# A change to a kernel

A Trainium2 kernel in Tile. Each change is traced through the code before it is run; then its result is given, and at the end why.

## The inputs

From the reference program:

~~~python
D_MODEL = 1024
BATCH = 1
SEQ = 512
DEPTH = 2
N_MIXERS = 2
SSM_GROUP = 16
SSM_GROUPS = D_MODEL // SSM_GROUP
SSM_STATE = 64
CONV_WIDTH = 3
FFN_HIDDEN = ((8 * D_MODEL + 3 * 256 - 1) // (3 * 256)) * 256
N_SSM_LAYERS = (DEPTH + 1) // 2
N_CONV_LAYERS = DEPTH // 2
RMS_EPS = 1e-6
DT_MIN = 1e-3
DT_MAX = 1e-1
N_ATTN_LAYERS = (DEPTH + 1) // 2
N_HGRN_LAYERS = DEPTH // 2
ATTN_HEAD_DIM = 64
ATTN_HEADS = D_MODEL // ATTN_HEAD_DIM
DILATED_PATTERNS = ((128, 1), (512, 4), (2048, 16))
N_GROUPS = len(DILATED_PATTERNS)
ROPE_THETA = 10000.0
HGRN_EXPAND = 128
HGRN_HEADS = D_MODEL // HGRN_EXPAND
HGRN_DK = HGRN_EXPAND
HGRN_DV = D_MODEL // HGRN_HEADS
HGRN_CHUNK = 64
D_FF = 4 * D_MODEL
LN_EPS = 1e-5
DEEPNORM_ALPHA = (2 * DEPTH) ** 0.25
DEEPNORM_BETA = (8 * DEPTH) ** -0.25
F32 = jnp.float32
_drawn_inputs = setup_inputs
def setup_inputs(seed=0):
    out = dict(first_inputs(seed))
    for name, value in second_inputs(seed + 1).items():
        if name != "x":
            out[name + "_2"] = value
    return out
def setup_inputs(seed=0):
    import zlib
    import numpy as np
    out = dict(_drawn_inputs(seed))
    spreads = {}
    factors = {'norm1_g': 4.498,
     'norm2_g': 6.319,
     'b_ada': 2.91,
     'ssm_a_re': 64.0,
     'ssm_a_im': 47.384,
     'ssm_log_step': 55.64,
     'ssm_b_re': 64.0,
     'ssm_b_im': 64.0,
     'ssm_c_re': 64.0,
     'ssm_c_im': 64.0,
     'final_g': 2.819,
     'hgrn_norm_g_2': 24.077,
     'lb_logits_2': 8.0}
    for name, (base, spread) in spreads.items():
        noise = np.random.default_rng([zlib.crc32(name.encode()), seed]).standard_normal(out[name].shape)
        drawn = base * np.exp(spread * noise) if base else spread * noise
        out[name] = __import__('jax').numpy.asarray(drawn.astype(out[name].dtype))
    for name, factor in factors.items():
        out[name] = (out[name] * factor).astype(out[name].dtype)
    return out
~~~

## The kernel

This version passes the check below. Parts that the changes do not touch are left out, as marked.

~~~python
# ... lines 1 to 4 stand in the diff
from concourse import mybir
from concourse._compat import with_exitstack
F32 = mybir.dt.float32
R32 = mybir.dt.float32r
I32 = mybir.dt.int32
AF = mybir.ActivationFunctionType
OP = mybir.AluOpType
PSUM = bass.MemoryType.PSUM
S = 512
D = 1024
KT = 8
RMS_EPS = 1e-6
LN_EPS = 1e-5
MAGIC = 12582912.0
def dap(t, off, pat):
    return bass.AP(tensor=t.tensor, offset=t.offset + off, ap=pat)
def make_consts():
    import numpy as np
    f = np.float32
    ident = np.eye(128, dtype=f)
    p = np.arange(128)
    one = np.ones((128, 1), f)
    ct = {
        "ident": ident,
        "sw": np.roll(ident, 64, axis=1),
        "sws": np.roll(ident, 64, axis=1) * np.where(p < 64, -1.0, 1.0).astype(f)[:, None],
        "sg": np.where(p < 64, -1.0, 1.0).astype(f)[:, None],
        "gs": np.where(p < 64, 1.0, -1.0).astype(f)[:, None],
        "hpi": one * f(math.pi / 2),
        "cm": one * (np.arange(64) != 0).astype(f)[None],
        "ci": one * np.arange(64, dtype=f)[None],
# ... lines 36 to 44 left out
    ct["m1"] = np.concatenate([prev, cur], 1)
    ct["m23"] = np.concatenate([cur, p3], 1)
# ... lines 47 to 51 left out
    ct["rst"] = one * (np.arange(512) % 64 != 0).astype(f)[None]
    offs, cols, o = {}, [], 0
    for k, v in ct.items():
        offs[k] = (o, v.shape[1])
        cols.append(v)
        o += v.shape[1]
    return np.ascontiguousarray(np.concatenate(cols, 1).astype(f)), offs
def make_rope():
    import numpy as np
# ... lines 61 to 63 left out
    ang = np.arange(S, dtype=f)[None, :] * inv[:, None]
# ... lines 65 to 69 left out
ROPE_ARR = make_rope()
VROWS0 = [("c", 8), ("norm1_g", 16), ("b_ada", 96)]
VROWS1 = [("norm2_g", 16), ("final_g", 8), ("conv_w", 24), ("hgrn_norm_g_2", 8), ("lb_logits_2", 16)]
VROWS2 = [("ln_mix_g_2", 16), ("ln_mix_b_2", 16), ("ln_ffn_g_2", 16), ("ln_ffn_b_2", 16)]
@with_exitstack
def body(ctx, tc, a, out, dbg=None, stop=None):
    nc = tc.nc
    V, A, P, T = nc.vector, nc.scalar, nc.gpsimd, nc.tensor
    const = ctx.enter_context(tc.tile_pool(name="const", bufs=1))
    act_p = ctx.enter_context(tc.tile_pool(name="act", bufs=1))
    raw_p = ctx.enter_context(tc.tile_pool(name="raw", bufs=3))
# ... lines 81 to 83 left out
    def psum(**cfg):
        es = stack()
        pool = es.enter_context(tc.tile_pool(name="ps_" + "_".join(cfg), bufs=1, space=PSUM, reuse_waits="tile"))
        for k, v in cfg.items():
            pools[k] = (pool, v)
        return es
    def pst(tag, shape=(128, 512)):
        pool, n = pools[tag]
        return pool.tile(list(shape), F32, name="ps_" + tag, tag="ps_" + tag, bufs=n)
    cmap = {}
    def load_consts(pool, first, last, eng=nc.scalar, **kw):
        o0 = CONST_OFF[first][0]
        o1 = sum(CONST_OFF[last])
# ... lines 97 to 101 left out
    def C(n):
        return cmap[n]
    xT = act_p.tile([128, KT, S], F32, name="xT")
    hhi = hlo = None
# ... lines 106 to 120 left out
    for i, nm in enumerate(("ssm_a_re", "ssm_a_im")):
# ... lines 122 to 130 left out
    for i, nm in enumerate(("ssm_b_re", "ssm_b_im")):
# ... lines 132 to 134 left out
        for nm, r in rows:
            eng.dma_start(rt[o:o + r, :], dap(a[nm], 0, [[128, r], [1, 128]]))
            o += r
    def rows_to_cols(rt, rows, i, tag="t"):
        n = sum(r for _, r in rows)
        pt = pst(tag)
# ... lines 141 to 144 left out
        for nm, r in rows:
# ... lines 146 to 148 left out
    for i, nm in enumerate(("ssm_c_re", "ssm_c_im")):
        nc.gpsimd.dma_start(crow[:, :, i, :], dap(a[nm], 0, [[64, 128], [64 * 128, 8], [1, 64]]))
    nc.gpsimd.dma_start(drow, dap(a["ssm_d"], 0, [[0, 128], [16, 64], [1, 16]]))
    ident = C("ident")
# ... lines 153 to 157 left out
    def load_x():
        for i, xt in enumerate(xtok):
            for j in range(2):
                pt = pst("x" if j else "t")
# ... lines 162 to 164 left out
    def load_raw(W, k0, nk, c0, ncol, M):
        raw = raw_p.tile([128, nk, ncol], F32, name="raw", tag="raw")
        nc.sync.dma_start(raw, dap(W, k0 * 128 * M + c0, [[M, 128], [128 * M, nk], [1, ncol]]))
        return raw
    mods = const.tile([128, 2, 48], F32, name="mods")
    def ada_pe(layer, m0, m1):
        for b in range(m0 // 2, m1 // 2):
            raw = raw_p.tile([128, 8, 256], F32, name="raw", tag="raw")
# ... lines 173 to 178 left out
            pt = pst("x")
# ... lines 180 to 185 left out
        for _ in range(n):
            if fillers:
                fillers.pop(0)()
    def ada_dve(layer, m0, m1):
        def one(b):
            def go():
                raw = raw_p.tile([128, 8, 256], F32, name="raw", tag="raw")
                nc.sync.dma_start(raw, dap(a["w_ada"], layer * D * 6 * D + b * 256, [[6 * D, 128], [128 * 6 * D, 8], [1, 256]]))
                acc = tm.tile([128, 256], F32, name="ada_acc", tag="ada_acc")
                V.tensor_scalar(acc, raw[:, 0, :], c_act[:, 0:1], None, op0=OP.mult)
                for k in range(1, 8):
                    V.scalar_tensor_tensor(acc, raw[:, k, :], c_act[:, k:k + 1], acc, op0=OP.mult, op1=OP.add)
                pt = pst("st")
                for s in range(2):
                    T.matmul(pt[:, s:s + 1], acc[:, s * 128:(s + 1) * 128], ones[:, 0:1], start=True, stop=True)
                o = layer * 48 + 2 * b
                V.tensor_tensor(mods[:, layer, 2 * b:2 * b + 2], pt[:, 0:2], VC["b_ada"][:, o:o + 2], op=OP.add)
            return go
        fillers.extend(one(b) for b in range(m0 // 2, m1 // 2))
# ... lines 205 to 211 left out
    def rstd_bc(ssum, ts, eps, inv=None, tag="st"):
        t0, n = ts
        nt = n // 128
        pt = pst(tag)
# ... lines 216 to 224 left out
        V.tensor_tensor(t, r, r, op=OP.mult)
        V.scalar_tensor_tensor(t, t, -0.5, v, op0=OP.mult, op1=OP.mult)
        V.scalar_tensor_tensor(r, t, 1.5, r, op0=OP.add, op1=OP.mult)
# ... lines 228 to 231 left out
    def accum_sq(ssum, m, ts, src):
        t0, n = ts
        dst = ssum[:, t0:t0 + n]
# ... lines 235 to 240 left out
    def split(hi, lo, src):
        A.copy(hi, src)
        V.tensor_tensor(lo, src, hi.bitcast(F32), op=OP.subtract)
# ... lines 244 to 248 left out
    def s5():
        rows_to_cols(vrow0, VROWS0, 0)
        A.activation(c_act, VC["c"], AF.Silu)
        def tiny(nm, n=64, pool=p1):
            return pool.tile([128, n], F32, name=nm)
        pt = pst("t")
# ... lines 255 to 300 left out
        A.activation(cs, ab, AF.Sin, scale=-1.0, bias=C("hpi"))
# ... lines 302 to 339 left out
        def swap(dst, src, eng=V):
# ... lines 341 to 368 left out
        V.tensor_scalar(th8, th, 8.0, None, op0=OP.mult)
# ... lines 370 to 409 left out
        def out_tables(f):
            g = slice(8 * f, 8 * f + 8)
            ft = pp.tile([128, 8, 8, 16], F32, name="ft", bufs=2)
            for i in range(2):
# ... lines 414 to 416 left out
                P.tensor_tensor(fi, c1[:, gs, None, :].to_broadcast([128, 4, 8, 16]), bc(pre_, slice(1, 9), gs), op=OP.mult)
                P.tensor_tensor(ft2, c2[:, gs, None, :].to_broadcast([128, 4, 8, 16]), bc(pim_, slice(1, 9), gs), op=OP.mult)
# ... lines 419 to 427 left out
        ssum = p1.tile([128, S], F32, name="w1t", tag="w1t", bufs=1)
        for k in range(KT):
            accum_sq(ssum, k, (0, S), xT[:, k, :])
        rb = rstd_bc(ssum, (0, S), RMS_EPS, tag="t")
        rbs = pp.tile([128, S], F32, name="rbs")
        A.copy(rbs, rb)
        ph1.close()
        psB.close()
        psC = psum(sD=1, sE=1, sF=1)
        hp_ = ctx.enter_context(tc.tile_pool(name="hh", bufs=1, side="right", reuse_waits="tile"))
        nonlocal hhi, hlo
        hhi = hp_.tile([128, KT, S], R32, name="hhi")
        hlo = hp_.tile([128, KT, S], R32, name="hlo")
        ps2 = pre.enter_context(tc.tile_pool(name="pre2", bufs=2, reuse_waits="tile"))
        def fg(x):
            return x.rearrange("p g c -> p (g c)")
        def rot(dst, src, sr, cr, op):
            rb_ = ps2.tile([128, 8, 64], F32, name="rb", bufs=1)
            tt(rb_, src, sr)
            q = pst("sB", (128, 8, 64))
            T.matmul(fg(q), C("sws"), fg(rb_), start=True, stop=True)
            tt(dst, src, cr)
            tt(dst, dst, q, op)
        def slab(f):
            g = slice(8 * f, 8 * f + 8)
# ... lines 453 to 455 left out
            A.activation(hf, hf, AF.Identity, bias=mod(0, 0)[:, f:f + 1])
            hc = ps2.tile([64, 8, 8, 16], F32, name="hc", bufs=1)
            for j in range(2):
                p = pst("sF" if j else "sA", (64, 4, 8, 16))
                for i in range(4):
                    T.transpose(p[:, i].rearrange("p g h -> p (g h)"), h[:, :, 7 - (4 * j + i)], ident)
                A.copy(hc[:, :, 4 * j:4 * j + 4, :].rearrange("p g l h -> p l g h"), p)
            ang, rn = (ps2.tile([128, 8, 64], F32, name=nm, bufs=1) for nm in ("ang", "rn"))
            sr, cr = (ps2.tile([128, 8, 64], F32, name=nm) for nm in ("sr", "cr"))
            tt(ang, w8[:, g][:, :, None].to_broadcast([128, 8, 64]), C("ci")[:, None, :].to_broadcast([128, 8, 64]))
            V.tensor_scalar(rn, ang, MAGIC, None, op0=OP.add)
            V.scalar_tensor_tensor(ang, rn, -MAGIC, ang, op0=OP.add, op1=OP.subtract)
            A.activation(sr, ang, AF.Sin, scale=-6.2831845)
            A.activation(rn, ang, AF.Abs)
            A.activation(cr, rn, AF.Sin, scale=-6.2831845, bias=C("hpi"))
            d0 = ps2.tile([128, 8, 64], F32, name="d0", bufs=1)
            P.tensor_tensor(d0, r8[:, g][:, :, None].to_broadcast([128, 8, 64]),
                            C("cm")[:, None, :].to_broadcast([128, 8, 64]), op=OP.mult)
            p = pst("sE", (128, 8, 64))
            for i in range(8):
                T.transpose(p[:, i, :], hc[:, i].rearrange("p l h -> p (l h)"), ident[0:64, 0:64])
            U = ps2.tile([128, 8, 64], F32, name="U", bufs=3)
            A.copy(U, p)
            yield
            p = pst("sB", (128, 8, 64))
# ... lines 481 to 487 left out
            rot(sp[:, :, 1:65], v, sr, cr, OP.subtract)
            yield
            ft = Ft[f]
            Y = ps2.tile([64, 8, 8, 16], F32, name="Y", bufs=1)
            for j in range(2):
                p = pst("sC", (64, 4, 8, 16))
                for i in range(4):
                    gi = 4 * j + i
                    T.matmul(p[:, i], U[:, gi, :], TT[:, :, 8 * f + gi, :], start=True, stop=False)
                    T.matmul(p[:, i], sp[:, gi, 0:64], ft[:, gi], start=False, stop=True)
                A.copy(Y[:, :, 4 * j:4 * j + 4, :].rearrange("p l g h -> p g l h"), p)
            p = pst("sD", (128, 8, 64))
            for l in range(8):
                T.transpose(p[:, l, :], Y[:, l].rearrange("p g h -> p (g h)"), ident[0:64, 0:64])
            y = ps2.tile([128, S], F32, name="y", bufs=1)
            A.activation(y.rearrange("p (c l) -> p l c", l=8), p, AF.Gelu_apprx_tanh)
            split(hhi[:, f, :], hlo[:, f, :], y)
            if f + 2 < 8:
                out_tables(f + 2)
            if stop == "s5":
                nc.sync.dma_start(dbg[:, f, :], y)
            yield
        pipeline([slab(f) for f in range(8)], 3)
        return psC
    psC = s5()
    psC.close()
# ... lines 514 to 520 stand in the diff
    if stop == "s5":
        return
    sm = ctx.enter_context(tc.tile_pool(name="sm", bufs=2, reuse_waits="tile"))
    wsp = ctx.enter_context(tc.tile_pool(name="wsp", bufs=3, reuse_waits="tile"))
    mixs = stack()
# ... lines 526 to 534 stand in the diff
        for k in range(0, nk, st):
            sl = slice(k, min(nk, k + st))
# ... lines 537 to 542 stand in the diff
        ps = pst("mm")
        cs = slice(sub * 128, sub * 128 + 128)
        for k in range(nk):
            h, l = xh[:, kx + k, t0:t0 + n], xl[:, kx + k, t0:t0 + n]
            T.matmul(ps[:, 0:n], hi[:, k, cs], h, start=(k == 0), stop=False)
            T.matmul(ps[:, 0:n], hi[:, k, cs], l, start=False, stop=False)
            T.matmul(ps[:, 0:n], lo[:, k, cs], h, start=False, stop=(k == nk - 1))
        return ps[:, 0:n]
    def run(blocks, xh, xl, kx, nk, k0=0, first=0, halves=HALF):
        if first:
            ld = [load(W, M, k0, nk, c0) for W, M, c0, _ in blocks[:first]]
            for ts in halves:
                for (W, M, c0, cb), w in zip(blocks[:first], ld):
                    for s in range(2):
                        cb(s, mm(w, s, xh, xl, kx, nk, ts), ts)
        for W, M, c0, cb in blocks[first:]:
            w = load(W, M, k0, nk, c0)
            pump()
            for s in range(2):
                cb(s, mm(w, s, xh, xl, kx, nk, FULL[0]), FULL[0])
    def chunks(nkt):
        sizes = [6] * ((nkt - 4) // 6)
        while sum(sizes) < nkt:
            sizes.append(4)
        assert sum(sizes) == nkt
        return [(sum(sizes[:i]), n) for i, n in enumerate(sizes)]
    def out_gemm(W, off, src, nkt, upd, done, feed=None):
        ch = chunks(nkt)
        W = dap(W, off, [[1, 1]])
        nch = len(ch)
        def part(c):
            k0, nk = ch[c]
            xh, xl, kx = src(c)
            last = c == nch - 1
            if not last:
                for b in range(4):
                    w = load(W, D, k0, nk, b * 256)
                    for s in range(2):
                        upd(2 * b + s, mm(w, s, xh, xl, kx, nk, FULL[0]), FULL[0], c, last)
            else:
                ld = [load(W, D, k0, nk, b * 512, 512) for b in range(2)]
                for ts in HALF:
                    for m in range(8):
                        upd(m, mm(ld[m // 4], m % 4, xh, xl, kx, nk, ts), ts, c, last)
                    done(ts)
        return ch, part
    def upd_gate(gcol, ssum):
        def upd(m, ps, ts, c, last):
            t0, n = ts
            x = xT[:, m, t0:t0 + n]
            V.scalar_tensor_tensor(x, ps, gcol[:, m:m + 1], x, op0=OP.mult, op1=OP.add)
            if last:
                accum_sq(ssum, m, ts, x)
        return upd
    def rms_to_h(gcol, shcol, ssum, ts, eps=RMS_EPS):
        t0, n = ts
        sl = slice(t0, t0 + n)
        rb = rstd_bc(ssum, ts, eps)
        for k in range(KT):
            t = sm.tile([128, n], F32, name="nt", tag="nt")
            V.scalar_tensor_tensor(t, xT[:, k, sl], gcol[:, k:k + 1], rb, op0=OP.mult, op1=OP.mult)
            A.activation(hhi[:, k, sl], t, AF.Identity, bias=shcol[:, k:k + 1])
            V.scalar_tensor_tensor(hlo[:, k, sl], t, shcol[:, k:k + 1], hhi[:, k, sl].bitcast(F32),
                                   op0=OP.add, op1=OP.subtract)
    def dump(nm):
        if stop == nm:
# ... lines 609 to 611 left out
    def ffn(w_in, w_in_off, w_out, w_out_off, F, gated, upd, done):
        Min = 2 * F if gated else F
        Wi = dap(w_in, w_in_off, [[1, 1]])
        hid = {}
        ch, part = out_gemm(w_out, w_out_off, lambda c: (hid[c][0], hid[c][1], 0), F // 128, upd, done)
        def up(c, first):
            k0, nk = ch[c]
            hi = hid_p.tile([128, 6, S], R32, name="hidh", tag="hidh")
            lo = hid_p.tile([128, 6, S], R32, name="hidl", tag="hidl")
            hid[c] = (hi, lo)
            blocks = []
            b = 0
            while b < nk:
                nb = min(2, nk - b)
                if gated:
# ... lines 627 to 631 left out
                    def cb_u(s, ps, ts, sil=sil, b=b):
                        sl = slice(ts[0], ts[0] + ts[1])
                        t = sil.pop((s, ts))
                        V.tensor_tensor(t, t, ps, op=OP.mult)
                        split(hi[:, b + s, sl], lo[:, b + s, sl], t)
                    blocks.append(((k0 + b) * 128, nb, cb_g))
                    blocks.append((F + (k0 + b) * 128, nb, cb_u))
                else:
                    def cb(s, ps, ts, b=b):
                        sl = slice(ts[0], ts[0] + ts[1])
# ... lines 642 to 648 left out
            ld = [load(Wi, Min, 0, 8, c0, nb * 128) for c0, nb, _ in blocks[:nf]]
# ... lines 650 to 677 left out
    def mix_add(m, ts, t):
        t0, n = ts
# ... lines 680 to 709 left out
    hid_p = tm = main.enter_context(tc.tile_pool(name="hid", bufs=2, reuse_waits="tile"))
    for ts in HALF:
# ... lines 712 to 722 left out
    def conv_blocks(Wc):
        st = {}
        def cb_c(s, ps, ts):
            t = tm.tile([128, ts[1]], F32, name="silu", tag="silu", bufs=4)
            A.copy(t, ps)
            st["c", s, ts] = t
        def mk_v(b):
            def cb_v(s, ps, ts):
                if (b, s) not in st:
                    cv = cv_p.tile([128, 2 + S], F32, name="cv", bufs=3)
                    V.memset(cv[:, 0:2], 0.0)
                    st[b, s] = cv
                V.tensor_tensor(st[b, s][:, 2 + ts[0]:2 + ts[0] + ts[1]], st.pop(("c", s, ts)), ps, op=OP.mult)
            return cb_v
        def mk_b(b):
            def cb_b(s, ps, ts):
                m = 2 * b + s
                if m % 4 == 0:
                    hid[m // 4] = tuple(hid_p.tile([128, 6, S], R32, name=n, tag=n) for n in ("hidh", "hidl"))
                hi, lo = hid[m // 4]
                cv = st.pop((b, s))
                t = cv_p.tile([128, S], F32, name="cvt")
                A.activation(t, cv[:, 2:2 + S], AF.Identity, scale=cw[:, 16 + m:17 + m])
                V.scalar_tensor_tensor(t, cv[:, 1:1 + S], cw[:, 8 + m:9 + m], t, op0=OP.mult, op1=OP.add)
                V.scalar_tensor_tensor(t, cv[:, 0:S], cw[:, m:m + 1], t, op0=OP.mult, op1=OP.add)
                V.tensor_tensor(t, t, ps, op=OP.mult)
                split(hi[:, m % 4, :], lo[:, m % 4, :], t)
            return cb_b
        bl = []
        for b in range(4):
            bl += [(Wc, 3 * D, D + b * 256, cb_c), (Wc, 3 * D, 2 * D + b * 256, mk_v(b)), (Wc, 3 * D, b * 256, mk_b(b))]
        return bl
    run(conv_blocks(dap(a["conv_w_in"], 0, [[1, 1]])), hhi, hlo, 0, 8, first=2)
    pump(len(fillers))
    ch, part = out_gemm(a["conv_w_out"], 0, lambda c: (hid[c][0], hid[c][1], 0), 8, upd_gate(mod(1, 2), ss2),
                        lambda ts: rms_to_h(gain[1, 4], mod(1, 3), ss2, ts))
    for c in range(2):
        part(c)
# ... lines 761 to 763 left out
    def final_rms(ts):
        t0, n = ts
        sl = slice(t0, t0 + n)
        rb = rstd_bc(ss3, ts, RMS_EPS)
        for k in range(KT):
            V.scalar_tensor_tensor(xT[:, k, sl], xT[:, k, sl], VC["final_g"][:, k:k + 1], rb, op0=OP.mult, op1=OP.mult)
            split(hhi[:, k, sl], hlo[:, k, sl], xT[:, k, sl])
    ffn(a["w_ffn_in"], D * 2 * FH, a["w_ffn_out"], FH * D, FH, True, upd_gate(mod(1, 5), ss3), final_rms)
    main.close()
# ... lines 773 to 775 left out
    def upd_deep(zsum, ncall):
        cnt = {}
        def upd(m, ps, ts, c, last):
            t0, n = ts
            sl = slice(t0, t0 + n)
            x = xT[:, m, sl]
# ... lines 782 to 785 left out
            if last:
                if m == 0:
                    V.tensor_copy(zsum[:, sl], x)
                else:
                    V.tensor_tensor(zsum[:, sl], zsum[:, sl], x, op=OP.add)
        return upd
    def layer_norm(gcol, bcol, zsum, ssq, ts, to_h=True):
        t0, n = ts
        sl = slice(t0, t0 + n)
        nt = n // 128
        pt = pst("st")
        for j in range(nt):
            T.matmul(pt[:, j:j + 1], zsum[:, t0 + j * 128:t0 + (j + 1) * 128], inv_d, start=True, stop=True)
        mu = sm.tile([128, 4], F32, name="ln_mu", tag="ln_mu")
        V.tensor_copy(mu[:, 0:nt], pt[:, 0:nt])
        mb = pst("st")
        for j in range(nt):
            T.matmul(mb[:, j * 128:(j + 1) * 128], mu[:, j:j + 1].to_broadcast([128, 128]), ident, start=True, stop=True)
        for k in range(KT):
            V.tensor_tensor(xT[:, k, sl], xT[:, k, sl], mb[:, 0:n], op=OP.subtract)
            accum_sq(ssq, k, ts, xT[:, k, sl])
        rb = rstd_bc(ssq, ts, LN_EPS)
        for k in range(KT):
            x = xT[:, k, sl]
            V.scalar_tensor_tensor(x, x, gcol[:, k:k + 1], rb, op0=OP.mult, op1=OP.mult)
            if to_h:
                A.activation(hhi[:, k, sl], x, AF.Identity, bias=bcol[:, k:k + 1])
                V.scalar_tensor_tensor(hlo[:, k, sl], x, bcol[:, k:k + 1], hhi[:, k, sl].bitcast(F32),
                                       op0=OP.add, op1=OP.subtract)
            A.activation(x, x, AF.Identity, bias=bcol[:, k:k + 1])
    def vcol(nm, layer):
        return VC[nm][:, 8 * layer:8 * layer + 8]
    at = stack()
    ap_ = at.enter_context(tc.tile_pool(name="at", bufs=2, reuse_waits="tile"))
    load_consts(ap_, "m1", "selB", bufs=1)
    rope = ap_.tile([128, 2, S], F32, name="rope", bufs=1)
    nc.scalar.dma_start(rope, a["rope"])
    DA = 3 * 3 * D
    Wa = dap(a["attn_w_in_2"], 0, [[1, 1]])
    zs, zq = new_ssum(), new_ssum()
    upd_a = upd_deep(zs, 4)
# ... lines 827 to 944 stand in the diff
            V.tensor_tensor(e2, mst2[:, :, :, 0], mx, op=OP.subtract)
            A.activation(e1, e1, AF.Exp, scale=0.125)
            A.activation(e2, e2, AF.Exp, scale=0.125)
            V.tensor_tensor(z, e1, pm[:, :, :, 1], op=OP.mult)
            V.tensor_tensor(f2, e2, mst2[:, :, :, 1], op=OP.mult)
            V.tensor_tensor(z, z, f2, op=OP.add)
# ... lines 951 to 959 stand in the diff
            f1 = sm8("jf1")
            V.tensor_copy(f1, pf)
# ... lines 962 to 996 stand in the diff
    m2 = stack()
    hid_p = tm = m2.enter_context(tc.tile_pool(name="hid2", bufs=2, reuse_waits="tile"))
    FF = a["ffn_w_up_2"].shape[2]
    zs, zq = new_ssum(), new_ssum()
    ffn(a["ffn_w_up_2"], 0, a["ffn_w_down_2"], 0, FF, False, upd_deep(zs, 0),
        lambda ts, zs=zs, zq=zq: layer_norm(vcol("ln_ffn_g_2", 0), vcol("ln_ffn_b_2", 0), zs, zq, ts))
    if dump("ffnb0"):
        return
    m2.close()
    hg = stack()
    hp = hg.enter_context(tc.tile_pool(name="hg", bufs=2, reuse_waits="tile"))
    hid_p = hg.enter_context(tc.tile_pool(name="hid3", bufs=1, reuse_waits="tile"))
    Wh = dap(a["hgrn_w_in_2"], 0, [[1, 1]])
    lbc = const.tile([128, 8], F32, name="lbc")
    olb = const.tile([128, 8], F32, name="olb")
    lt = VC["lb_logits_2"]
    lm = hp.tile([128, 8], F32, name="lm", bufs=1)
    le = hp.tile([128, 2, 8], F32, name="le", bufs=1)
    V.tensor_tensor(lm, lt[:, 0:8], lt[:, 8:16], op=OP.max)
    for i in range(2):
        V.tensor_tensor(le[:, i], lt[:, 8 * i:8 * i + 8], lm, op=OP.subtract)
    A.activation(le, le, AF.Exp)
    V.tensor_tensor(lm, le[:, 0], le[:, 1], op=OP.add)
    V.reciprocal(lm, lm)
    V.tensor_tensor(lbc, le[:, 1], lm, op=OP.mult)
    V.tensor_tensor(olb, le[:, 0], lm, op=OP.mult)
    inv_k = const.tile([128, 1], F32, name="inv_k")
    V.memset(inv_k, 1.0 / 128)
    aT = []
    for i in range(2):
        t = hp.tile([128, 4, 128], F32, name=f"aT{i}", bufs=1)
        P.memset(t, 0.0)
        aT.append(t)
    load_consts(hp, "tri", "rst", bufs=1)
    tri = C("tri").bitcast(I32)
    rst = C("rst")
    hid = {}
    psG.close()
    psG = psum(mm=3, ka=2, ho=1, kv=1, st=1)
    def hgrn_pair(b, first):
        wq = load(Wh, 3 * D, 0, 8, b * 256)
        wf = load(Wh, 3 * D, 0, 8, D + b * 256)
        w2 = lambda nm, **k: hp.tile([128, 2, S], F32, name=nm, **k)
        qs, ke, sg = w2("hq"), w2("hk"), w2("hsg", bufs=1)
        for ts in (HALF if first else FULL):
            sl = slice(ts[0], ts[0] + ts[1])
            for s in range(2):
                A.activation(qs[:, s, sl], mm(wq, s, hhi, hlo, 0, 8, ts), AF.Silu)
            for s in range(2):
                ps = mm(wf, s, hhi, hlo, 0, 8, ts)
                A.activation(sg[:, s, sl], ps, AF.Sigmoid)
                A.activation(ke[:, s, sl], ps, AF.Sigmoid, scale=-1.0)
        wv = load(Wh, 3 * D, 0, 8, 2 * D + b * 256)
        v = hp.tile([128, 4, 256], F32, name="hv")
        for t in range(4):
            ps = pst("mm")[:, 0:256]
            for k in range(8):
                h, l = (x[:, k, nat_tile(t)] for x in (hhi, hlo))
# ... lines 1055 to 1057 left out
            A.copy(v[:, t], ps)
        for s in range(2):
            m = 2 * b + s
            if m % 4 == 0:
                hid[m // 4] = tuple(hid_p.tile([128, 4, S], R32, name=n) for n in ("hidh", "hidl"))
            hi, lo = hid[m // 4]
            t = hp.tile([128, S], F32, name="hf")
# ... lines 1065 to 1069 left out
            ex = hp.tile([128, S], F32, name="hx")
            dec = hp.tile([128, 8], F32, name="hdec")
            A.activation(ex, bf, AF.Exp)
            A.activation(dec, bb[:, :, 63], AF.Exp)
            qd = hp.tile([128, S], F32, name="hqd")
            V.tensor_tensor(qd, qs[:, s], ex, op=OP.mult)
            ex2 = hp.tile([128, S], F32, name="hx")
            A.activation(ex2, bf, AF.Exp, scale=-1.0)
            V.tensor_scalar(ke[:, s], ke[:, s], olb[:, m:m + 1], None, op0=OP.mult)
            kd = hp.tile([128, S], F32, name="hkd", bufs=1)
            V.tensor_tensor(kd, ke[:, s], ex2, op=OP.mult)
            ex3 = hp.tile([128, 8, 64], F32, name="hx")
            V.tensor_tensor(ex3, bb[:, :, 63:64].to_broadcast([128, 8, 64]), bb, op=OP.subtract)
            A.activation(ex3, ex3, AF.Exp)
            kk = ex3.rearrange("p c i -> p (c i)")
            V.tensor_tensor(kk, kk, ke[:, s], op=OP.mult)
            kps = pst("ka", (128, 4, 128))
            for t_ in range(4):
                T.transpose(kps[:, t_], kk[:, nat_tile(t_)], ident)
            kt = hp.tile([128, 4, 128], F32, name="hkt", bufs=1)
            A.copy(kt, kps)
            aps = pst("ka", (128, 4, 128))
            for t_ in range(4):
                T.matmul(aps[:, t_], kd[:, nat_tile(t_)], qd[:, nat_tile(t_)], start=True, stop=True)
# ... lines 1094 to 1097 left out
            st = None
            for c in range(8):
                t_, hf = c // 2, c % 2
                rows = slice(64 * hf, 64 * hf + 64)
# ... lines 1102 to 1105 left out
                if c < 7:
# ... lines 1107 to 1113 left out
                    st = ns
# ... lines 1115 to 1122 left out
    ch, part = out_gemm(a["hgrn_w_out_2"], 0, lambda c: (hid[c][0], hid[c][1], 0), 8, upd_deep(zs2, 0),
# ... lines 1124 to 1129 left out
    psG = psum(mm=5, st=3)
# ... lines 1131 to 1135 left out
    hid_p = tm = m3.enter_context(tc.tile_pool(name="hid4", bufs=2, reuse_waits="tile"))
# ... lines 1137 to 1155 left out
def kernel(**inputs):
# ... lines 1157 to 1161 left out
    for name in _INS:
        v = _np.ascontiguousarray(inputs[name])
        arrays[f"in_{name}_dram"] = v
        args[name] = nc.dram_tensor(f"in_{name}_dram", v.shape, mybir.dt.from_np(v.dtype), kind="ExternalInput").ap()
    arrays["in_consts_dram"] = CONST_ARR
    args["consts"] = nc.dram_tensor("in_consts_dram", CONST_ARR.shape, F32, kind="ExternalInput").ap()
    arrays["in_rope_dram"] = ROPE_ARR
    args["rope"] = nc.dram_tensor("in_rope_dram", ROPE_ARR.shape, F32, kind="ExternalInput").ap()
# ... lines 1170 to 1174 left out
~~~

## The check

Each version is built for the chip and then run in the instruction-level simulator with its race detector on. The run must end, and the outputs must be finite and agree with the reference within bounds. A version can fail by a data race, a semaphore race, a deadlock, NaN or inf, wrong values, a read of memory that it has not written, or a refusal by the build. The simulator fills memory that was never written with NaN and refuses most reads of bytes that still belong to an earlier tile. Tile gives a tile its slot at its first write; tiles of one tag take their slots in the order in which the code first writes them, while other ready work may be reordered; a deadlock over slots is found when the kernel is built. The race detector takes semaphore waits and drains, with what follows from them, as order. Queue order serves between TensorE's matmuls and transposes, except in the row-tile case below; on another engine it does not order a compute instruction's write after an earlier compute instruction's read, whatever the distance. It also counts as data races, when nothing orders them, two engines on one PSUM bank and 32-partition quadrant, reads included; two matmuls from different row tiles of one tiling mode into one bank and quadrant; and two Pool instructions in which different Q7 cores both read or both write the same 16 partitions, the cores being counted from each operand's start partition. A wait on an engine's compute instruction covers its earlier compute instructions. Most reads of SBUF or PSUM bytes last written under another tensor's name are refused, padding included.

## Change 1, to the kernel above

~~~diff
--- before.py
+++ after.py
@@ -1,4 +1,5 @@
 import math
+from collections import defaultdict
 from contextlib import ExitStack
 import concourse.bass as bass
 import concourse.tile as tile
@@ -514,7 +515,7 @@
     psA.close()
     psG = psum(mm=5, st=3)
     for i, rows in enumerate((VROWS1, VROWS2)):
-        rt = const.tile([128, 128], F32, name="vrow")
+        rt = raw_p.tile([128, 8, 256], F32, name="raw", tag="raw")[:, 0, 0:128]
         load_rows(rt, rows, nc.gpsimd)
         rows_to_cols(rt, rows, i + 1, "st")
     pre.close()
@@ -526,9 +527,7 @@
     tm = mixs.enter_context(tc.tile_pool(name="mixp", bufs=2, reuse_waits="tile"))
     FULL = [(0, S)]
     HALF = [(0, 256), (256, 256)]
-    def load(W, M, k0, nk, c0, ncol=256):
-        raw = raw_p.tile([128, nk, ncol], F32, name="raw", tag="raw")
-        nc.sync.dma_start(raw, dap(W, k0 * 128 * M + c0, [[M, 128], [128 * M, nk], [1, ncol]]))
+    def split_w(raw, nk, ncol):
         hi = wsp.tile([128, nk, ncol], R32, name="whi", tag="whi")
         lo = wsp.tile([128, nk, ncol], R32, name="wlo", tag="wlo")
         st = max(1, min(nk, 1024 // ncol))
@@ -537,6 +536,8 @@
             A.copy(hi[:, sl], raw[:, sl])
             V.tensor_tensor(lo[:, sl], raw[:, sl], hi[:, sl].bitcast(F32), op=OP.subtract)
         return hi, lo
+    def load(W, M, k0, nk, c0, ncol=256):
+        return split_w(load_raw(W, k0, nk, c0, ncol, M), nk, ncol)
     def mm(w, sub, xh, xl, kx, nk, ts):
         hi, lo = w
         t0, n = ts
@@ -827,118 +828,142 @@
     Wao = dap(a["attn_w_out_2"], 0, [[1, 1]])
     def nat_tile(tt_):
         return slice(tt_ * 128, tt_ * 128 + 128)
-    def v_proj(g, b4):
-        w = load(Wa, DA, 0, 8, (3 * g + 2) * D + b4 * 256)
-        v = ap_.tile([128, 4, 256], F32, name="v", bufs=3)
-        for t in range(4):
-            ps = pst("mm")[:, 0:256]
-            for k in range(8):
-                if g == 0:
-                    h, l = (x[:, k, nat_tile(t)] for x in (hhi, hlo))
-                else:
-                    h, l = (x[:, k, :].rearrange("p (j r) -> p r j", r=4)[:, t, :] for x in (hhi, hlo))
-                T.matmul(ps, h, w[0][:, k], start=(k == 0), stop=False)
-                T.matmul(ps, h, w[1][:, k], start=False, stop=False)
-                T.matmul(ps, l, w[0][:, k], start=False, stop=(k == 7))
-            A.copy(v[:, t], ps)
-        return v
-    def qk_proj(g, i, b4):
-        w = load(Wa, DA, 0, 8, (3 * g + i) * D + b4 * 256)
-        res = []
-        for s in range(2):
-            ps = mm(w, s, hhi, hlo, 0, 8, FULL[0])
-            qc = ap_.tile([128, S], F32, name="qc")
+    def nat(x, t):
+        return x[:, nat_tile(t)]
+    def cls(x, t):
+        return x.rearrange("p (j r) -> p r j", r=4)[:, t, :]
+    vv, qk = {}, {}
+    def v_items(g, b4):
+        box = {}
+        def one(t):
+            def go():
+                if t == 0:
+                    box["w"] = load(Wa, DA, 0, 8, (3 * g + 2) * D + b4 * 256)
+                    vv[g] = ap_.tile([128, 4, 256], F32, name="v", bufs=3)
+                hi, lo = box["w"]
+                ps = pst("mm")[:, 0:256]
+                for k in range(8):
+                    h, l = ((nat if g == 0 else cls)(x[:, k, :], t) for x in (hhi, hlo))
+                    T.matmul(ps, h, hi[:, k], start=(k == 0), stop=False)
+                    T.matmul(ps, h, lo[:, k], start=False, stop=False)
+                    T.matmul(ps, l, hi[:, k], start=False, stop=(k == 7))
+                A.copy(vv[g][:, t], ps)
+            return go
+        return [one(t) for t in range(4)]
+    def qk_load(g, pr):
+        raw = raw_p.tile([128, 8, 256], F32, name="raw", tag="raw")
+        for i in range(2):
+            nc.sync.dma_start(raw[:, :, 128 * i:128 * i + 128],
+                              dap(a["attn_w_in_2"], (3 * g + i) * D + pr * 128, [[DA, 128], [128 * DA, 8], [1, 128]]))
+        return split_w(raw, 8, 256)
+    def qk_items(g, pr):
+        box = {}
+        def part(i, w, ts):
+            if i not in box:
+                box[i] = qk[g, pr, i] = ap_.tile([128, S], F32, name="qk", bufs=12)
+            t0, n = ts
+            qc = ap_.tile([128, n], F32, name="qc", tag="qc")
+            sw = ap_.tile([128, n], F32, name="qsw", tag="qsw")
+            sl = slice(t0, t0 + n)
+            ps = mm(w, i, hhi, hlo, 0, 8, ts)
             A.copy(qc, ps)
-            sw = ap_.tile([128, S], F32, name="qsw")
             for q in range(4):
                 nc.gpsimd.dma_start(sw[32 * q:32 * q + 32], qc[32 * (q ^ 1):32 * (q ^ 1) + 32])
-            t = qc
-            V.tensor_tensor(t, ps, rope[:, 0], op=OP.mult)
-            V.tensor_tensor(sw, sw, rope[:, 1], op=OP.mult)
-            q = ap_.tile([128, S], F32, name="qk", bufs=12)
-            dst = q
+            t, u = qc, sw
+            V.tensor_tensor(t, ps, rope[:, 0, sl], op=OP.mult)
+            V.tensor_tensor(u, u, rope[:, 1, sl], op=OP.mult)
+            dst = box[i][:, sl]
             if g:
-                t, sw = (x.rearrange("p (j r) -> p r j", r=4) for x in (t, sw))
-                dst = q.rearrange("p (r j) -> p r j", r=4)
-            V.tensor_tensor(dst, t, sw, op=OP.add)
-            res.append(q)
-        return res
-    def attn_batch(b4):
-        qk = {}
-        vv = {}
-        for g in range(3):
-            for i in range(2):
-                qk[g, i] = qk_proj(g, i, b4)
-            vv[g] = v_proj(g, b4)
-        ohi = ap_.tile([128, 2, S], R32, name="ohi", bufs=1)
-        olo = ap_.tile([128, 2, S], R32, name="olo", bufs=1)
-        for pr in range(2):
-            q1, k1, q2, k2, q3, k3 = (qk[g, i][pr] for g in range(3) for i in range(2))
-            mst = ap_.tile([128, 4, 2, 2], F32, name="mst")
-            mst2 = ap_.tile([128, 4, 2, 2], F32, name="mst2")
-            pvs = []
-            for hh in range(2):
+                t, u = (x.rearrange("p (j r) -> p r j", r=4) for x in (t, u))
+                dst = box[i].rearrange("p (r j) -> p r j", r=4)[:, :, t0 // 4:(t0 + n) // 4]
+            V.tensor_tensor(dst, t, u, op=OP.add)
+        def one(i):
+            def go():
+                if i == 0:
+                    box["w"] = qk_load(g, pr)
+                part(i, box["w"], FULL[0])
+            return go
+        return [one(0), one(1)], part
+    def soft_steps(pr, steps, base):
+        b = {}
+        hc0 = 128 * (pr % 2)
+        def scores(hh, u):
+            def go():
+                if "mst" not in b:
+                    b["mst"] = ap_.tile([128, 4, 2, 2], F32, name="mst")
+                    b["mst2"] = ap_.tile([128, 4, 2, 2], F32, name="mst2")
+                q1, k1, q2, k2, q3, k3 = (qk[g, pr, i] for g in range(3) for i in range(2))
                 rows = slice(64 * hh, 64 * hh + 64)
-                pv = pst("pv", (128, 8, 64))
-                for u in range(4):
-                    sc = pst("sc", (128, 2, 256))
-                    for s in range(2):
-                        t = (2 * u + s) % 4
-                        if u < 2:
-                            if t:
-                                T.matmul(sc[:, s], q1[rows, nat_tile(t)], k1[rows, (t - 1) * 128:(t + 1) * 128],
-                                         start=True, stop=True)
-                            else:
-                                T.matmul(sc[:, s, 128:256], q1[rows, nat_tile(t)], k1[rows, nat_tile(t)],
-                                         start=True, stop=True)
+                sc = pst("sc", (128, 2, 256))
+                p = ap_.tile([128, 2, 256], F32, name="p", tag="p", bufs=3)
+                stt = b["mst"] if u < 2 else b["mst2"]
+                nm = ap_.tile([128, 2], F32, name="nm", bufs=4)
+                for s in range(2):
+                    t = (2 * u + s) % 4
+                    if u < 2:
+                        if t:
+                            T.matmul(sc[:, s], q1[rows, nat_tile(t)], k1[rows, (t - 1) * 128:(t + 1) * 128],
+                                     start=True, stop=True)
                         else:
-                            T.matmul(sc[:, s, 0:128], q2[rows, nat_tile(t)], k2[rows, nat_tile(t)],
+                            T.matmul(sc[:, s, 128:256], q1[rows, nat_tile(t)], k1[rows, nat_tile(t)],
                                      start=True, stop=True)
-                            T.matmul(sc[:, s, 128:256], q3[rows, nat_tile(t)], k3[rows, nat_tile(t)],
-                                     start=True, stop=True)
-                    p = ap_.tile([128, 2, 256], F32, name="p", tag="p", bufs=2)
-                    stt = mst if u < 2 else mst2
-                    nm = ap_.tile([128, 2], F32, name="nm", bufs=4)
-                    for s in range(2):
-                        t = (2 * u + s) % 4
-                        c0 = 128 if (u < 2 and t == 0) else 0
-                        msk = C("m1") if u < 2 else C("m23")
-                        V.tensor_tensor_reduce(p[:, s, c0:256], sc[:, s, c0:256], msk[:, c0:256], 1.0, -3e38,
-                                               OP.add, OP.max, accum_out=stt[:, t, hh, 0:1])
-                        V.tensor_scalar(nm[:, s:s + 1], stt[:, t, hh, 0:1], -0.125, None, op0=OP.mult)
-                        A.activation(p[:, s, c0:256], p[:, s, c0:256], AF.Exp, scale=0.125, bias=nm[:, s:s + 1],
-                                     accum_out=stt[:, t, hh, 1:2])
-                    pt_ps = pst("pt", (128, 4, 128))
-                    pt = ap_.tile([128, 4, 128], F32, name="pt", bufs=2)
-                    for s in range(2):
-                        t = (2 * u + s) % 4
-                        for kk in range(2):
-                            if u < 2 and t == 0 and kk == 0:
-                                continue
-                            T.transpose(pt_ps[:, 2 * s + kk], p[:, s, kk * 128:kk * 128 + 128], ident)
-                    lo_ = 1 if u == 0 else 0
-                    if u % 2:
-                        A.copy(pt[:, lo_:4], pt_ps[:, lo_:4])
                     else:
-                        V.tensor_copy(pt[:, lo_:4], pt_ps[:, lo_:4])
-                    for s in range(2):
-                        t = (2 * u + s) % 4
-                        hc = slice((2 * pr + hh) * 64, (2 * pr + hh) * 64 + 64)
-                        o = pv[:, (0 if u < 2 else 4) + t]
-                        if u < 2:
-                            if t:
-                                T.matmul(o, pt[:, 2 * s], vv[0][:, t - 1, hc], start=True, stop=False)
-                            T.matmul(o, pt[:, 2 * s + 1], vv[0][:, t, hc], start=(t == 0), stop=True)
-                        else:
-                            T.matmul(o, pt[:, 2 * s], vv[1][:, t, hc], start=True, stop=False)
-                            T.matmul(o, pt[:, 2 * s + 1], vv[2][:, t, hc], start=False, stop=True)
-                pvs.append(pv)
+                        T.matmul(sc[:, s, 0:128], q2[rows, nat_tile(t)], k2[rows, nat_tile(t)],
+                                 start=True, stop=True)
+                        T.matmul(sc[:, s, 128:256], q3[rows, nat_tile(t)], k3[rows, nat_tile(t)],
+                                 start=True, stop=True)
+                for s in range(2):
+                    t = (2 * u + s) % 4
+                    c0 = 128 if (u < 2 and t == 0) else 0
+                    msk = C("m1") if u < 2 else C("m23")
+                    V.tensor_tensor_reduce(p[:, s, c0:256], sc[:, s, c0:256], msk[:, c0:256], 1.0, -3e38,
+                                           OP.add, OP.max, accum_out=stt[:, t, hh, 0:1])
+                    V.tensor_scalar(nm[:, s:s + 1], stt[:, t, hh, 0:1], -0.125, None, op0=OP.mult)
+                    A.activation(p[:, s, c0:256], p[:, s, c0:256], AF.Exp, scale=0.125, bias=nm[:, s:s + 1],
+                                 accum_out=stt[:, t, hh, 1:2])
+                b["p", hh, u] = p
+            return go
+        def transp(hh, u):
+            def go():
+                p = b.pop(("p", hh, u))
+                pt_ps = pst("pt", (128, 4, 128))
+                pt = ap_.tile([128, 4, 128], F32, name="pt", bufs=2)
+                for s in range(2):
+                    t = (2 * u + s) % 4
+                    for kk in range(2):
+                        if u < 2 and t == 0 and kk == 0:
+                            continue
+                        T.transpose(pt_ps[:, 2 * s + kk], p[:, s, kk * 128:kk * 128 + 128], ident)
+                lo_ = 1 if u == 0 else 0
+                A.copy(pt[:, lo_:4], pt_ps[:, lo_:4])
+                b["pt", hh, u] = pt
+            return go
+        def pvals(hh, u):
+            def go():
+                if u == 0:
+                    b["pv", hh] = pst("pv", (128, 8, 64))
+                pt, pv = b.pop(("pt", hh, u)), b["pv", hh]
+                for s in range(2):
+                    t = (2 * u + s) % 4
+                    hc = slice(hc0 + hh * 64, hc0 + hh * 64 + 64)
+                    o = pv[:, (0 if u < 2 else 4) + t]
+                    if u < 2:
+                        if t:
+                            T.matmul(o, pt[:, 2 * s], vv[0][:, t - 1, hc], start=True, stop=False)
+                        T.matmul(o, pt[:, 2 * s + 1], vv[0][:, t, hc], start=(t == 0), stop=True)
+                    else:
+                        T.matmul(o, pt[:, 2 * s], vv[1][:, t, hc], start=True, stop=False)
+                        T.matmul(o, pt[:, 2 * s + 1], vv[2][:, t, hc], start=False, stop=True)
+            return go
+        def sm8(nm_):
+            return ap_.tile([128, 4, 2], F32, name=nm_, bufs=1)
+        def joint1():
+            mst, mst2 = b["mst"], b["mst2"]
             pm = pst("ox", (128, 4, 2, 2))
             for r in range(4):
                 for qb in range(4):
                     T.matmul(pm[32 * qb:32 * qb + 32, r], C("selA")[:, 32 * r:32 * r + 32],
                              mst[:, qb], start=True, stop=True, tile_position=(0, 32 * qb))
-            sm8 = lambda nm_: ap_.tile([128, 4, 2], F32, name=nm_)
             mx, e1, e2, z, f2 = (sm8(n_) for n_ in ("jm", "je1", "je2", "jz", "jf2"))
             V.tensor_tensor(mx, mst2[:, :, :, 0], pm[:, :, :, 0], op=OP.max)
             V.tensor_tensor(e1, pm[:, :, :, 0], mx, op=OP.subtract)
@@ -951,9 +976,12 @@
             V.reciprocal(z, z)
             V.tensor_tensor(e1, e1, z, op=OP.mult)
             V.tensor_tensor(f2, e2, z, op=OP.mult)
-            fm = ap_.tile([128, 4, 4, 2], F32, name="fm")
+            fm = ap_.tile([128, 4, 4, 2], F32, name="fm", bufs=1)
             V.tensor_tensor(fm, e1[:, :, None, :].to_broadcast([128, 4, 4, 2]),
                             C("qbm")[:, None, :, None].to_broadcast([128, 4, 4, 2]), op=OP.mult)
+            b["fm"], b["f2"] = fm, f2
+        def joint2():
+            fm, f2 = b["fm"], b["f2"]
             pf = pst("ox", (128, 4, 2))
             for r in range(4):
                 T.matmul(pf, C("selB")[:, 128 * r:128 * r + 128], fm[:, r], start=(r == 0), stop=(r == 3))
@@ -962,35 +990,88 @@
             os1 = ap_.tile([128, 4, 2, 64], F32, name="os1", bufs=1)
             os2 = ap_.tile([128, 4, 2, 64], F32, name="os2", bufs=1)
             for hh in range(2):
-                V.tensor_tensor(os1[:, :, hh], pvs[hh][:, 0:4], f1[:, :, hh, None].to_broadcast([128, 4, 64]), op=OP.mult)
-                V.tensor_tensor(os2[:, :, hh], pvs[hh][:, 4:8], f2[:, :, hh, None].to_broadcast([128, 4, 64]), op=OP.mult)
+                pv = b["pv", hh]
+                V.tensor_tensor(os1[:, :, hh], pv[:, 0:4], f1[:, :, hh, None].to_broadcast([128, 4, 64]), op=OP.mult)
+                V.tensor_tensor(os2[:, :, hh], pv[:, 4:8], f2[:, :, hh, None].to_broadcast([128, 4, 64]), op=OP.mult)
+            b["os"] = os1, os2
+        def joint3():
+            os1, os2 = b["os"]
+            if pr % 2 == 0:
+                att["o"] = tuple(ap_.tile([128, 2, S], R32, name=n_, bufs=1) for n_ in ("ohi", "olo"))
+            ohi, olo = att["o"]
             t1, t2 = pst("ox", (128, 4, 128)), pst("ox", (128, 4, 128))
             for t in range(4):
                 T.transpose(t1[:, t], os1[:, t].rearrange("p h e -> p (h e)"), ident)
+            for t in range(4):
                 T.transpose(t2[:, t], os2[:, t].rearrange("p h e -> p (h e)"), ident)
-            o = ap_.tile([128, S], F32, name="p", tag="p", bufs=2)
+            o = os1.rearrange("p q h e -> p (q h e)")
             A.copy(o, t1.rearrange("p q t -> p (q t)"))
             V.tensor_tensor(o.rearrange("p (j r) -> p r j", r=4), o.rearrange("p (j r) -> p r j", r=4), t2, op=OP.add)
-            split(ohi[:, pr], olo[:, pr], o)
-        last = b4 == 3
-        if not last:
-            for b in range(4):
-                w = load(Wao, D, 2 * b4, 2, b * 256)
-                for s in range(2):
-                    upd_a(2 * b + s, mm(w, s, ohi, olo, 0, 2, FULL[0]), FULL[0], b4, False)
+            split(ohi[:, pr % 2], olo[:, pr % 2], o)
+        units = [(hh, u) for hh in range(2) for u in range(4)]
+        for i, (hh, u) in enumerate(units):
+            steps[base + i].append((0, scores(hh, u)))
+            steps[base + i + LT].append((1, transp(hh, u)))
+            steps[base + i + LP].append((2, pvals(hh, u)))
+        steps[base + 8].append((3, joint1))
+        steps[base + 7 + LP].append((4, joint2))
+        steps[base + 8 + LP].append((5, joint3))
+    att = {}
+    def out_items(b4):
+        box = {}
+        def one(m):
+            def go():
+                if m % 4 == 0:
+                    box["w"] = load(Wao, D, 2 * b4, 2, (m // 4) * 512, 512)
+                ohi, olo = att["o"]
+                upd_a(m, mm(box["w"], m % 4, ohi, olo, 0, 2, FULL[0]), FULL[0], b4, False)
+            return go
+        return [one(m) for m in range(8)]
+    LT, LP = 2, 3
+    NP = 8
+    psG.close()
+    psG = psum(mm=2, sc=2, pt=1, pv=2, ox=1)
+    its = [qk_items(g, 0) for g in range(3)]
+    ld = [qk_load(g, 0) for g in range(2)]
+    for ts in HALF:
+        for g in range(2):
+            for i in range(2):
+                its[g][1](i, ld[g], ts)
+    for f in its[2][0] + v_items(0, 0) + v_items(1, 0) + v_items(2, 0):
+        f()
+    steps = defaultdict(list)
+    for p in range(NP):
+        base = 8 * p
+        soft_steps(p, steps, base)
+        if p + 1 < NP:
+            q = [f for g in range(3) for f in qk_items(g, p + 1)[0]]
+            if p % 2 == 0:
+                if p:
+                    v = [v_items(g, p // 2) for g in range(3)]
+                    for st_, fs in ((-1, v[0][0:2]), (0, v[0][2:] + v[1][0:1]), (1, v[1][1:4]), (2, v[2][0:3]),
+                                    (3, v[2][3:] + q[0:1]), (4, q[1:2]), (5, q[2:4]), (6, q[4:6]),
+                                    (7, out_items(p // 2 - 1))):
+                        steps[base + st_].extend((-1, f) for f in fs)
+                else:
+                    for i, f in enumerate(q):
+                        steps[base + i + 1].append((-1, f))
+            else:
+                for i, f in enumerate(q):
+                    steps[base + i + 1].append((-1, f))
         else:
-            ld = [load(Wao, D, 2 * b4, 2, b * 512, 512) for b in range(2)]
-            nonlocal psG
-            psG.close()
-            psG = psum(mm=5, st=3)
-            for ts in HALF:
-                for m in range(8):
-                    upd_a(m, mm(ld[m // 4], m % 4, ohi, olo, 0, 2, ts), ts, b4, True)
-                layer_norm(vcol("ln_mix_g_2", 0), vcol("ln_mix_b_2", 0), zs, zq, ts)
+            for i, f in enumerate(out_items(NP // 2 - 2)):
+                steps[base + i].append((-1, f))
+    for st_ in range(max(steps) + 1):
+        for _, f in sorted(steps[st_], key=lambda x: x[0]):
+            f()
+    ld = [load(Wao, D, D // 128 - 2, 2, b * 512, 512) for b in range(2)]
+    ohi, olo = att["o"]
     psG.close()
-    psG = psum(mm=3, sc=2, pt=1, pv=1, ox=1)
-    for b4 in range(4):
-        attn_batch(b4)
+    psG = psum(mm=5, st=3)
+    for ts in HALF:
+        for m in range(8):
+            upd_a(m, mm(ld[m // 4], m % 4, ohi, olo, 0, 2, ts), ts, 3, True)
+        layer_norm(vcol("ln_mix_g_2", 0), vcol("ln_mix_b_2", 0), zs, zq, ts)
     at.close()
     if dump("mixb0"):
         return
~~~

### Trace

1. The hunks, in order.
 - Import of `defaultdict`.
 - `rt` moves from `const` tag `vrow` to a view of a `raw` tile (3 slots).
 - `load` is divided into `load_raw` plus `split_w`, with the same tags `raw`, `whi`, `wlo`.
 - `v_proj`, `qk_proj` and `attn_batch` become closures: `v_items`, `qk_load`, `qk_items`, `soft_steps`, `out_items`. State is kept in `vv`, `qk`, `att`, `b` and `box`.
 - PSUM goes from mm=3, sc=2, pt=1, pv=1, ox=1 to mm=2, sc=2, pt=1, pv=2, ox=1.
 - `p` gets 3 slots; `fm` and the `sm8` tiles get 1; `o` becomes a view of `os1`.
 - A step table orders the closures of 8 head pairs, base 8p, with LT=2 and LP=3. The last out-projection moves to the end.

2. The `raw` view. `load_rows(rt, rows, nc.gpsimd)` fills 16+8+24+8+16 = 72 rows, then 16*4 = 64 rows. The tile is `[128, 8, 256]` and the view `[:, 0, 0:128]` is `[128, 128]`, the old shape. The body of `rows_to_cols` that reads it is left out; its `n = sum(r ...)` is printed. Nothing printed goes past those rows.

3. `load` and `split_w`. `load_raw(W, k0, nk, c0, ncol, M)` builds the same DMA that the removed lines built, and the argument order in the call matches. In `qk_load` the two DMAs fill columns 0:128 and 128:256 of all 8 k rows, so the full `raw` is written before `split_w(raw, 8, 256)` reads it.

4. PSUM count: 2+2+1+2+1 = 8 banks of 2 KiB, which is exactly the 8 banks per partition. The `pv` shape (128, 8, 64) is 512 fp32, one bank. The sum fits.

5. `part` with halves. For g=1, ts=(256,256): `t` is `[128, 4, 64]` after the rearrange, and `dst` is `[:, :, 64:128]` of a `[128, 4, 128]` view, so the shapes agree. Columns 0:64 come from the first half. All of the `qk` tile is written before the first score.

6. Do the 12 `qk` slots suffice? Pair 2's six tiles are first written at steps 9 to 14. They need pair 0's tiles, whose last score reads are at step 7. Pair 3's begin at step 19, and pair 1's scores end at step 15. No cycle arises there.

7. `p` has 3 slots: scores of unit i+2 (key 0) come before the transpose of unit i (key 1), so three are live. `pt` has 2: the transpose of i+1 (key 1) comes before pvals of i (key 2), so two are live. `pv` has 2: pair p takes them at base+3 and base+7, joint2 reads both at base+10, and the next pair takes one at base+11. Each count fits exactly.

8. `ox` has 1 slot and holds `t1`, then `t2`. `A.copy(o, ...)` depends only on `t1` and on the `os1` transposes. It can run while TensorE waits to write `t2`. The second `for t in range(4)` loop puts all `t1` transposes ahead of the first `t2` write in traced order, and this does not block.

9. The V tiles: which tile does `vv[g]` name when `pvals` runs? `v_items` sets `vv[g] = ap_.tile([128, 4, 256], ...)` inside `go` at t == 0, and `pvals` looks up `vv[0]`, `vv[1]`, `vv[2]` inside its own `go`. Neither lookup carries b4. The steps for pair 1 (base 8) are `steps[base + i + LP]`:
 - i=4 (hh 1, u 0): step 15
 - i=5 (1,1): step 16
 - i=6 (1,2): step 17
 - i=7 (1,3): step 18

 The V steps for p=2 (base 16, b4=1), all with key -1, hence first in their step:
 - step 15: `v[0][0:2]`
 - step 16: `v[0][2:] + v[1][0:1]`
 - step 17: `v[1][1:4]`
 - step 18: `v[2][0:3]`
 - step 19: `v[2][3:] + q[0:1]`

10. Running them. At step 15 `vv[0]` becomes the b4=1 tile with t=0,1 written. Then pvals(1,0) of pair 1 multiplies by it, although pair 1 belongs to b4=0. That is already a wrong value, though finite. At step 16 t=2,3 are written and pvals(1,1) reads t=1,2,3 of the same wrong tile. At step 17 `vv[1]` is the complete new tile, and `vv[2]` is still the old one.

11. Step 18: `v[2][0]` replaces `vv[2]`, and items 0, 1, 2 write `[:, 0]`, `[:, 1]`, `[:, 2]`. Then pvals(1,3) runs with u=3, s=1: t = (6+1) % 4 = 3, and `T.matmul(o, pt[:, 2 * s + 1], vv[2][:, t, hc], start=False, stop=True)` reads `vv[2][:, 3, 192:256]`. Its only writer, `v[2][3]`, is traced at step 19. With 3 slots of tag `v`, this is the sixth tile; its slot held the old `vv[2]`. The bytes read still belong to that earlier tile.

12. Could ordering rescue the read? Dependencies are recorded in traced order, so the read has no earlier write of t=3 to depend on. The later `A.copy(vv[g][:, t], ps)` for t=3 becomes a write that must follow the read. The read thus precedes its data on every schedule. The old tile is not stuck either: all its traced readers come earlier, so its slot is released and no deadlock arises first.

13. Does the same pattern occur elsewhere? For p=4 and p=6 the offsets repeat at steps 34 and 50. In p=7, `out_items(2)` takes steps 56 to 63 and reads `att["o"]`. Pair 6's joint3, at 48+8+3 = 59 (key 5), replaces `att["o"]`. Item m=4 at step 60 then reads `ohi[:, 1]` of the new tile, and pair 7's joint3 writes that only at step 67. This is a second read before the write.

14. `out_items(0)` at step 23 reads what pair 1's joint3 wrote at 8+11 = 19, and pair 2 replaces it at 27. `out_items(1)` at 39 lies between 35 and 43. Both are in order.

15. Weighing. The wrong V in step 10 is met earlier in time but shows only when outputs are compared. The read of `vv[2][:, 3]` at step 18 is refused when it happens, before any comparison, and is certain on every schedule. The `att["o"]` fault would come later with the same kind of refusal. The forecast is a read of bytes not yet written in their tile, still holding the earlier V tile.

Verdict before the run: it reads memory that it has not written, or goes out of bounds (chance of passing: 2 in 100).

### Result

The version read memory that it had not written, or went out of bounds.

~~~text
RuntimeError: Attempt to read data for sbuf tensor v_11203 (id: 1070) accessed memory that's potentially conflicting with
  - v_9891 (line 842, id: 929)
~~~

## Trying a fix

Step 11 found it: v_11203 is the new `vv[2]`; its unwritten t=3 block still belongs to v_9891. V items must follow pair p-1's last reads. Step 13's second fault has a twin: `out_items(2)` already runs at step 55, so steps 56 to 63 add it again.

~~~diff
--- before.py
+++ after.py
@@ -1049,7 +1049,7 @@
                 if p:
                     v = [v_items(g, p // 2) for g in range(3)]
-                    for st_, fs in ((-1, v[0][0:2]), (0, v[0][2:] + v[1][0:1]), (1, v[1][1:4]), (2, v[2][0:3]),
-                                    (3, v[2][3:] + q[0:1]), (4, q[1:2]), (5, q[2:4]), (6, q[4:6]),
-                                    (7, out_items(p // 2 - 1))):
+                    for st_, fs in ((1, v[0][0:2]), (2, v[0][2:]), (3, v[1][0:3]), (4, v[1][3:] + v[2][0:2]),
+                                    (5, v[2][2:] + q[0:1]), (6, q[1:4]),
+                                    (7, q[4:6] + out_items(p // 2 - 1))):
                         steps[base + st_].extend((-1, f) for f in fs)
                 else:
@@ -1059,7 +1059,4 @@
                 for i, f in enumerate(q):
                     steps[base + i + 1].append((-1, f))
-        else:
-            for i, f in enumerate(out_items(NP // 2 - 2)):
-                steps[base + i].append((-1, f))
     for st_ in range(max(steps) + 1):
         for _, f in sorted(steps[st_], key=lambda x: x[0]):
~~~

For pair 2, V0 fills at steps 17 and 18, after its last old read at 16 and before 19. V1 and V2 start at 19 and 20, after the old reads at 18, and end by 21, when `pvals` first needs them. Every reuse follows its last reader, so three slots suffice. The q items end at base+7, before the next scores. `out_items(2)` runs once at 55, between 51 and 59. Left-out lines in `upd_deep` and timing-dependent races remain the risk. Chance of passing: 86 in 100.

The patched version passed the check.

The run confirms the patch as a whole: V tiles moved to base+1 to base+5 and `out_items(2)` called once; the patched version was not run on a chip. Neither hunk was run alone. The patch cures the fault. It gives up the V work placed at base-1 and base, and it drops the second run of `out_items(2)`, which was spread over steps 56 to 63. Items placed at 56 to 58, instead of 55, would also precede `joint3` at 59.

## Why change 1 failed

The deciding rule is the check's: for most reads, a matmul's operands included, a tile's bytes must be written before they are read. Before the change, `attn_batch` made its own `vv` and filled all three tiles before any pair used them, so a lookup could meet only its own batch's complete tile. With the shared `vv[g]`, the place in the step table alone decides which tile a lookup meets.

The second fault is in the code, though no run shows it alone. Each batch's out-projection must be added to `xT` once, and from the `att["o"]` that this batch filled. Before the change one call per `b4` gave both, with `ohi` and `olo` local to the call.

A chip would be harmed too. By the code, pair 1 multiplies by the next batch's V, and the last block holds stale bytes.

The trace in hindsight. The forecast was right. Steps 9 to 11 decided it by running the table with real step numbers. Step 13 is incomplete: the p=6 table already calls `out_items(p // 2 - 1)`, which is `out_items(2)`, at step 55. The p=7 branch therefore runs `out_items(2)` again at steps 56 to 63: items 0 to 3 add batch 2 a second time, and items 4 to 7 meet the tile that pair 6 made, with `ohi[:, 1]` unwritten at step 60. The patched version removes that branch and passes, but no run isolates its effect. The first result confirms a read through a V tile of bytes that belong to an earlier V tile, v_9891, but the message does not say that v_9891 is the old `vv[2]`, as step 11 takes it to be. The failing run shows nothing of the `att["o"]` read.

To carry over. When direct code is turned into deferred closures over a shared dictionary, list for each key the step of every rebinding and every lookup, and check that each lookup meets the intended tile and that the bytes it reads there are already written. Also count how often each batch of work is scheduled.
